# A change to a kernel

A Trainium2 kernel in raw Bass. Each change is traced through the code before it is run; then its result is given, and at the end why.

## The inputs

From the reference program:

~~~python
D_MODEL = 1024
BATCH = 1
SEQ = 512
DEPTH = 1
DEC_BATCH = 8
DEC_SEQ = 4
PAST_LEN = 4096
PAGE_SIZE = 128
SB_HEADS = 8
SB_HEAD_DIM = 64
SB_WIDTH = SB_HEADS * SB_HEAD_DIM
SB_Q_BLOCK = 128
SB_BIAS_INIT = -6.0
HG_HEADS = 8
HG_DK = 64
HG_DV = 64
HG_WIDTH_K = HG_HEADS * HG_DK
HG_WIDTH_V = HG_HEADS * HG_DV
HG_CHUNK = 32
N_GROUPS = 4
EXPERTS_PER_GROUP = 8
N_EXPERTS = N_GROUPS * EXPERTS_PER_GROUP
TOP_K = 2
D_FF_EXPERT = 512
MOE_BLOCK = 64
RMS_EPS = 1e-6
D_IN = 3 * SB_WIDTH + 2 * HG_WIDTH_K + 2 * HG_WIDTH_V + 2 * D_MODEL
kernel_name = "hybrid_stickbreak_hgrn2_hmoe_step"
_drawn_inputs = setup_inputs
def setup_inputs(seed: int = 0) -> dict:
    key = jax.random.key(seed)
    ks = jax.random.split(key, 24)
    f32 = jnp.float32
    n_pages = PAST_LEN // PAGE_SIZE
    n_used = DEC_BATCH * n_pages
    n_pool = n_used + n_used // 4
    def nrm(k, shape, scale):
        return jax.random.normal(k, shape, f32) * scale
    return {
        "x_prompt": nrm(ks[0], (BATCH, SEQ, D_MODEL), 1.0),
        "x_sample": nrm(ks[1], (DEC_BATCH, DEC_SEQ, D_MODEL), 1.0),
        "cache_k": nrm(ks[2], (DEPTH, n_pool, PAGE_SIZE, SB_HEADS, SB_HEAD_DIM), 1.0),
        "cache_v": nrm(ks[3], (DEPTH, n_pool, PAGE_SIZE, SB_HEADS, SB_HEAD_DIM), 1.0),
        "page_table": jax.random.permutation(ks[4], n_pool)[:n_used].reshape(DEC_BATCH, n_pages).astype(jnp.int32),
        "state_hgrn": nrm(ks[5], (DEPTH, DEC_BATCH, HG_HEADS, HG_DK, HG_DV), 0.5),
        "norm1_w": 1.0 + nrm(ks[6], (DEPTH, D_MODEL), 0.01),
        "w_in": nrm(ks[7], (DEPTH, D_MODEL, D_IN), D_MODEL ** -0.5),
        "q_norm_w": 1.0 + nrm(ks[8], (DEPTH, SB_HEAD_DIM), 0.01),
        "k_norm_w": 1.0 + nrm(ks[9], (DEPTH, SB_HEAD_DIM), 0.01),
        "sb_bias": SB_BIAS_INIT + nrm(ks[23], (DEPTH, SB_HEADS), 0.1),
        "lb_logits": nrm(ks[10], (DEPTH + 1, HG_WIDTH_K), 0.1),
        "hg_norm_w": 1.0 + nrm(ks[11], (DEPTH, HG_DV), 0.01),
        "w_branch_a": nrm(ks[12], (DEPTH, SB_WIDTH, D_MODEL), SB_WIDTH ** -0.5),
        "w_branch_b": nrm(ks[13], (DEPTH, HG_WIDTH_V, D_MODEL), HG_WIDTH_V ** -0.5),
        "w_out": nrm(ks[14], (DEPTH, D_MODEL, D_MODEL), D_MODEL ** -0.5),
        "norm2_w": 1.0 + nrm(ks[15], (DEPTH, D_MODEL), 0.01),
        "w_group_router": nrm(ks[16], (DEPTH, D_MODEL, N_GROUPS), D_MODEL ** -0.5),
        "b_group_router": nrm(ks[17], (DEPTH, N_GROUPS), 0.01),
        "w_expert_router": nrm(ks[18], (DEPTH, D_MODEL, N_EXPERTS), D_MODEL ** -0.5),
        "b_expert_router": nrm(ks[19], (DEPTH, N_EXPERTS), 0.01),
        "w_gate_exp": nrm(ks[20], (DEPTH, N_EXPERTS, D_MODEL, D_FF_EXPERT), D_MODEL ** -0.5),
        "w_up_exp": nrm(ks[21], (DEPTH, N_EXPERTS, D_MODEL, D_FF_EXPERT), D_MODEL ** -0.5),
        "w_down_exp": nrm(ks[22], (DEPTH, N_EXPERTS, D_FF_EXPERT, D_MODEL), D_FF_EXPERT ** -0.5),
    }
def setup_inputs(seed=0):
    import zlib
    import numpy as np
    out = dict(_drawn_inputs(seed))
    spreads = {}
    factors = {'norm1_w': 2.885,
     'q_norm_w': 8.0,
     'k_norm_w': 5.229,
     'sb_bias': 13.775,
     'hg_norm_w': 7.348,
     'norm2_w': 3.977,
     'b_group_router': 41.04,
     'b_expert_router': 3.963}
    for name, (base, spread) in spreads.items():
        noise = np.random.default_rng([zlib.crc32(name.encode()), seed]).standard_normal(out[name].shape)
        drawn = base * np.exp(spread * noise) if base else spread * noise
        out[name] = jnp.asarray(drawn.astype(out[name].dtype))
    for name, factor in factors.items():
        out[name] = (out[name] * factor).astype(out[name].dtype)
    return out
~~~

## The kernel

This version passes the check below. Parts that the changes do not touch are left out, as marked.

~~~python
from contextlib import ExitStack
import concourse.bass as bass
from concourse import mybir
F32 = mybir.dt.float32
F32R = mybir.dt.float32r
I32 = mybir.dt.int32
# ... lines 7 to 13 stand in the diff
SEQ = 512
NB = 8
TQ = 4
TS = NB * TQ
T = SEQ + TS
TH = T // 2
NT = 5
ROWS = [P] * 4 + [TS]
H = 8
# ... lines 23 to 29 stand in the diff
CHUNK = 32
NE = 32
NG = 4
EG = NE // NG
FF = 512
FJ = FF // P
BLK = 64
KMAX = T // BLK
NOVF = 2 * T // BLK
NBLK = NE + NOVF
SCALE = float(DH) ** -0.5
EPS = 1e-6
BIG = 1e30
PARTS = 2 * KD * FF + KD * P
# ... lines 44 to 49 stand in the diff
    def __call__(self, ins):
        ins.then_inc(self.sem, 1)
        self.n += 1
    def wait(self):
        self.eng.wait_ge(self.sem, self.base + self.n)
def hybrid_step(nc, a):
    ctx = ExitStack()
    with ctx:
        def sb(name, shape, dt=F32):
            return ctx.enter_context(nc.sbuf_tensor(name, shape, dt))
        signals = {}
        def S(name):
            if name not in signals:
                signals[name] = ctx.enter_context(nc.semaphore(name))
            return signals[name]
        ps = ctx.enter_context(nc.psum_tensor("ps", [P, 8, 512], F32))
# ... lines 66 to 91 left out
        with ExitStack() as mixers:
            hT, osbT, ybT = (mixers.enter_context(nc.sbuf_tensor(name, [P, k, T], F32))
                             for name, k in (("hT", KD), ("osbT", CT), ("ybT", CT)))
            mixers.enter_context(nc.sbuf_tensor("mixers_rest", [P, PARTS - 2 * KD * T], F32))
# ... lines 96 to 99 left out
        arena = sb("arena", [P, ARENA])
# ... lines 101 to 116 left out
        vtok = carve(16640, NT, W)
        hqT = carve(19200, CT, T)
        ftok = carve(21376, NT, W)
        itok = carve(23936, NT, W)
        gT = carve(26496, CT, T)
        A0 = 28672
        xt = carve(A0, NT, D)
        kout = carve(A0 + 5120, NT, W)
        sq = [carve(A0 + 7680, CT, T)] * 2 + [carve(A0, CT, T)]
        rs = [carve(A0 + 9856, CT, T)] * 2 + [carve(A0 + 2176, CT, T)]
        a_z = carve(A0, AZ)
        a_e = carve(A0 + 1280, AZ)
        a_ln = carve(A0 + 2560, AZ)
        a_t = carve(A0 + 3840, AZ)
        a_L = carve(A0 + 8960, AZ)
        a_A = carve(A0 + 5120, 2, AZ)
# ... lines 133 to 142 stand in the diff
        g_e2 = carve(g0 + 3584, W)
        qd = carve(g0 + 4096, CT, P)
        kd = carve(g0 + 4608, CT, P)
        kdec = carve(g0 + 5120, W)
        scm = carve(g0 + 5632, H, P)
        d_kt = carve(0, 2, GP, 512)
        D0 = 4096
        d_z = carve(D0, 2, 128)
        d_e = carve(D0 + 256, 2, 128)
        d_ln = carve(D0 + 512, 2, 128)
        d_t = carve(D0 + 768, 2, 128)
        d_L = carve(D0 + 1024, 2, 128)
        d_R = carve(D0 + 1280, 4, 128)
        d_A = carve(D0 + 1792, 4, 128)
        qblk = carve(D0 + 2304, NB, 32)
        obase = carve(D0 + 2560, CT, 64)
# ... lines 159 to 165 left out
        vring = carve(17664, 4, GP, 512)
        kring = carve(36864, 2, GP, 512)
# ... lines 168 to 171 left out
        wab = [carve(9472, CT, D), carve(13568, CT, D)]
        x2 = carve(17664, NT, D)
        gw = [[carve(25856 + 4096 * i + 2048 * e, KD, 256) for e in range(2)] for i in range(2)]
# ... lines 175 to 199 left out
        w_in = a["w_in"][0].rearrange("(p k) n -> p k n", k=KD)
        w_br = [a[n][0].rearrange("(c p) n -> p c n", p=P) for n in ("w_branch_a", "w_branch_b")]
        CHUNKS = [("cols", qT), ("cols", kT), ("rows", vtok), ("cols", hqT), ("rows", ftok), ("rows", itok),
                  ("cols", gT)]
        JOBS = [(c, j) for c, (kind, _) in enumerate(CHUNKS) for j in range(4 if kind == "cols" else NT)]
# ... lines 205 to 207 left out
        GATE_AT = [7 * 512, 9 * 512]
# ... lines 209 to 215 left out
        a_z_off, a_L_off = A0, A0 + 8960
# ... lines 217 to 236 left out
        def _(sp):
            for i in range(NT):
                sp.dma_start(xt[0:ROWS[i], i, :], x_tok[i]).then_inc(S(f"x_loaded_{i}"), 16)
            for c in range(len(CHUNKS)):
                if c >= 3:
                    sp.wait_ge(S("projected"), CHUNK_END[c - 3])
                sp.dma_start(wring[:, c % 3], w_in[:, :, 512 * c:512 * c + 512]).then_inc(S(f"w_in_{c % 3}"), 16)
# ... lines 244 to 262 left out
            def pages_of(b, g):
                return [sp.value_load(pages[0:1, bass.ds(b * NPAGES + NPAGES - 1 - GP * g - j, 1)],
                                      min_val=0, max_val=a["cache_k"].shape[1] - 1) for j in range(GP)]
            def key_loads(b, g):
                n = b * NGRP + g
                for j, page in enumerate(pages_of(b, g)):
                    if not (isinstance(n, int) and n < 2):
                        sp.wait_ge(S("page_turned"), GP * (n - 2) + j + 1)
                    sp.dma_start(kring[:, g % 2, j, :], a["cache_k"][0, bass.ds(page, 1)].rearrange("a s h d -> (a s) (h d)")
                                 ).then_inc(S(f"cache_k_{g % 2}"), 16)
            def value_loads(b, g):
                n = b * NGRP + g
                numbers = pages_of(b, g)
                if not (isinstance(n, int) and n < 4):
                    sp.wait_ge(S("values_summed"), n - 3)
                for j, page in enumerate(numbers):
                    sp.dma_start(vring[:, g % 4, j, :], a["cache_v"][0, bass.ds(page, 1)].rearrange("a s h d -> (a s) (h d)")
                                 ).then_inc(S(f"cache_v_{g % 4}"), 16)
            def before(b, g, lag):
                return (b, g - lag) if g >= lag else (b - 1, g - lag + NGRP)
# ... lines 283 to 285 left out
            for g in range(2):
                key_loads(0, g)
            sp.wait_ge(S("chunk_states"), 16)
            p_out = a["new_hgrn_prompt"][0, 0].rearrange("(c e) k v -> e k c v", e=2)
            for e in range(2):
                sp.dma_start(p_out[e], state[64 * e:64 * e + 64, 0, :, 64 * e:64 * e + 64]
                             ).then_inc(S("states_stored"), 16)
            sp.wait_ge(S("sample_states"), NB)
            for e in range(2):
                for b in range(NB):
                    sp.dma_start(st_out[e, :, b], state0[64 * e:64 * e + 64, b, :, 64 * e:64 * e + 64]
                                 ).then_inc(S("states_stored"), 16)
            sp.wait_ge(S("yb"), 1)
            sp.wait_ge(S("new_rows"), 4)
            for g in range(2, NGRP):
                value_loads(0, g - 2)
                key_loads(0, g)
            def gate_loads(q):
# ... lines 304 to 319 stand in the diff
            w_out = a["w_out"][0].rearrange("(k p) n -> p k n", p=P)
            k = 0
            for o, n in WO_PARTS:
                if o == WO_PARTS[-1][0]:
                    sp.wait_ge(S("decoded"), NB)
                sp.dma_start(each(arena[:, o:o + D * n], n), w_out[:, k:k + n]).then_inc(S("w_out"), 16)
                k += n
            for q in range(2, KD // 2):
                sp.wait_ge(S("branch_products"), 8 * (q - 1))
                gate_loads(q)
            def expert_rows(n, u):
                if not (isinstance(n, int) and n < 2):
                    sp.wait_ge(S("rows_turned"), n - 1)
                sp.dma_start(xg[0:BLK, u, :], xg_dram[bass.ds(n * BLK, BLK), :]).then_inc(S(f"rows_{u}"), 16)
            def gate_up_weights(n, u):
                late = not (isinstance(n, int) and n < 2)
# ... lines 336 to 343 left out
            def down_weights(n, u):
                if not (isinstance(n, int) and n < 2):
# ... lines 346 to 359 left out
            with sp.Fori(2, NE // 2) as it:
# ... lines 361 to 367 left out
            with sp.Fori(0, NOVF) as i:
# ... lines 369 to 388 left out
        def _(pool):
            chain = Chain(pool, S("pool_chain"))
            def select(v, pattern, op, fill, base, cm):
                chain(nc.gpsimd.affine_select(out=v, in_=v, compare_op=op, fill=fill, base=base, pattern=pattern,
# ... lines 393 to 397 left out
            chain(nc.gpsimd.memset(flat(ybT), 0.0))
# ... lines 399 to 430 left out
            pool.dma_start(xg_dram[0:full * P, :].rearrange("(n p) d -> p n d", p=P),
                           flat(ybT)[:, 0:D].unsqueeze(1).to_broadcast([P, full, D])).then_inc(S("rows_zeroed"), 16)
            pool.dma_start(xg_dram[full * P:NBLK * BLK, :], flat(ybT)[0:NBLK * BLK - full * P, 0:D]
                           ).then_inc(S("rows_zeroed"), 16)
            extra = yg_dram[NE * BLK:NBLK * BLK, :].rearrange("(n p) d -> p n d", p=BLK)
            pool.dma_start(extra, flat(ybT)[0:BLK, 0:D].unsqueeze(1).to_broadcast([BLK, NOVF, D])
# ... lines 437 to 440 left out
            chain(nc.gpsimd.iota(gcol_i, pattern=[[1, NG], [0, EG]], base=0, channel_multiplier=0))
            chain(nc.gpsimd.iota(ecol_i, pattern=[[1, NE]], base=0, channel_multiplier=0))
# ... lines 443 to 467 left out
        def _(pe):
            mm = nc.tensor.matmul
            turn = nc.tensor.transpose
            pe.wait_ge(S("constants"), 1)
            for i, r in enumerate(ROWS):
                pe.wait_ge(S("x_normed"), i + 1)
                for kk in range(2):
                    n = 2 * i + kk
                    if n >= 4:
                        pe.wait_ge(S("hT"), n - 3)
                    for c in range(4):
                        cols = xt[0:r, i, :].rearrange("p (m k) -> p k m", k=KD)[:, 4 * kk + c, :]
                        last = turn(ps[:, 4 + n % 4, P * c:P * c + r], cols, ident[0:r, 0:r])
                    last.then_inc(S("x_turned"), 1)
            pe.wait_ge(S("hT"), 2 * NT)
            def project(n):
                c, j = JOBS[n]
                bank = 4 + 2 * (n % 2)
# ... lines 486 to 489 left out
                for k in range(KD):
                    if CHUNKS[c][0] == "cols":
                        for hf in range(2):
                            last = mm(ps[:, bank + hf, 0:TH], wring[:, c % 3, k, P * j:P * j + P],
                                      hT[:, k, TH * hf:TH * hf + TH], start=k == 0, stop=k == KD - 1)
                    else:
                        last = mm(ps[0:ROWS[j], bank, :], hT[:, k, P * j:P * j + ROWS[j]], wring[:, c % 3, k, :],
                                  start=k == 0, stop=k == KD - 1)
                last.then_inc(S("projected"), 1)
            def head_sums(m):
                pe.wait_ge(S("squares"), m + 1)
                for c in range(CT):
                    if m or c >= 2:
                        pe.wait_ge(S("head_roots"), 4 * m + max(c - 1, 0))
                    for hf in range(2):
                        last = mm(ps[:, 2 * (c % 2) + hf, 0:TH], headones[:, :], sq[m][:, c, TH * hf:TH * hf + TH],
# ... lines 506 to 522 left out
            def attn_scores(h):
# ... lines 524 to 528 left out
                for s in range(4):
                    o = SB_OFF[s]
                    last = mm(ps[:, o // 512, o % 512:o % 512 + SB_LEN[s]], kT[r0:r0 + 64, h // 2, P * s:P * s + P],
                              qT[r0:r0 + 64, h // 2, P * s:SEQ], start=True, stop=True)
                last.then_inc(S("attn_scores"), 1)
            def attn_remain(h):
                pe.wait_ge(S("attn_losses"), h + 1)
                for s in (0, 1, 3, 2):
                    o = SB_OFF[s]
                    bank, c0 = o // 512, o % 512
                    last = mm(ps[:, bank, c0:c0 + SB_LEN[s]], tri_ge[:, :], a_L[:, o:o + SB_LEN[s]],
                              start=True, stop=s == 3)
                    for j in range(s + 1, 4):
                        skip = P * (j - s)
                        last = mm(ps[:, bank, c0 + skip:c0 + SB_LEN[s]], ones[:, :],
                                  a_L[:, SB_OFF[j]:SB_OFF[j] + SB_LEN[j]], start=False, stop=j == 3)
                last.then_inc(S("attn_remains"), 1)
            def attn_values(h):
# ... lines 547 to 550 left out
                for s in range(4):
                    last = mm(ps[r0:r0 + 64, 3, P * s:SEQ], vtok[:, s, DH * h:DH * h + DH],
# ... lines 553 to 567 left out
            for i in range(5):
# ... lines 569 to 577 left out
                for c in range(CT):
                    mm(ps[:, 0, r * c:r * c + r], ftok[0:r, i, P * c:P * c + P], le[0:r, 0:r], start=True, stop=True)
                mm(ps[0:r, 1, :], gt[0:r, 0:r], ftok[0:r, i, :], start=True, stop=True)
# ... lines 581 to 589 left out
                for e in range(2):
                    for c in range(CT):
                        last = mm(ps[0:r, 3 + e, r * c:r * c + r], kd[64 * e:64 * e + 64, c, 0:r],
                                  qd[64 * e:64 * e + 64, c, 0:r], start=True, stop=True)
                last.then_inc(S("hg_scores"), 1)
                if prompt:
                    for k in range(4):
                        for c in range(CT):
                            last = mm(ps[:, KV_BANK[k], P * c:P * c + P], kdec[CHUNK * k:CHUNK * k + CHUNK, P * c:P * c + P],
# ... lines 599 to 601 left out
                for c in range(CT):
                    for e in range(2):
                        mm(ps[64 * e:64 * e + 64, 1, r * c:r * c + r], itok[0:r, i, P * c + 64 * e:P * c + 64 * e + 64],
                           scm[0:r, 4 * e + c, 0:r], start=c == 0, stop=False, skip_group_check=True)
                if prompt:
                    for k in range(4):
# ... lines 608 to 611 left out
                        for c in range(CT):
                            last = mm(ps[:, 1, P * c + CHUNK * k:P * c + CHUNK * k + CHUNK], state[:, (4 * i + k) % 8, c, :],
                                      qd[:, c, CHUNK * k:CHUNK * k + CHUNK], start=False, stop=True, skip_group_check=True)
                    last.then_inc(S("hg_out"), 1)
                else:
                    pe.wait_ge(S("states_loaded"), 32 * NB)
                    for b in range(NB):
                        for c in range(CT):
                            last = mm(ps[:, 1, TS * c + TQ * b:TS * c + TQ * b + TQ], state0[:, b, c, :],
# ... lines 621 to 623 left out
                    for b in range(NB):
                        if b >= 4:
                            pe.wait_ge(S("sample_states"), b - 3)
                        for c in range(CT):
                            last = mm(ps[:, KV_BANK[b % 4], P * c:P * c + P], kdec[0:r, P * c:P * c + P],
                                      ib[0:r, b, P * c:P * c + P], start=True, stop=True)
                        last.then_inc(S("sample_kv"), 1)
            pe.wait_ge(S("sample_states"), NB)
            head_sums(2)
            pe.wait_ge(S("q_blocks"), 1)
            for c in range(CT):
                last = mm(ps[0:TS, 4, 64 * c:64 * c + 64], kT[:, c, SEQ:T], qblk[:, :, 8 * c:8 * c + 8],
                          start=True, stop=True)
            last.then_inc(S("new_products"), 1)
            pe.wait_ge(S("new_rows"), 2)
            mm(ps[0:TS, 5, 0:256], tri_ge[0:TS, 0:TS], n_L[0:TS, :], start=True, stop=True).then_inc(S("new_products"), 1)
            pe.wait_ge(S("new_act"), 4)
            for c in range(CT):
                last = mm(ps[:, 6, 64 * c:64 * c + 64], vtok[0:TS, 4, P * c:P * c + P],
                          n_e[0:TS, 64 * c:64 * c + 64], start=True, stop=True)
            last.then_inc(S("new_products"), 1)
            def turn_keys(b, g, j):
# ... lines 646 to 652 stand in the diff
                last.then_inc(S("page_turned"), 1)
            def page_scores(b, g, j):
                n = b * NGRP + g
                if j == 0:
                    pe.wait_ge(S("kT_act"), 2 * n + 2)
                    pe.wait_ge(S("kT_dve"), 2 * n + 2)
                    if not isinstance(n, int) or n >= 2:
                        pe.wait_ge(S("page_args"), n - 1)
                for c in range(CT):
                    last = mm(ps[:, 4 + g % 2, 32 * j + 8 * c:32 * j + 8 * c + 8], d_kt[:, g % 2, j, P * c:P * c + P],
                              qblk[:, bass.ds(b, 1), 8 * c:8 * c + 8], start=True, stop=True)
                if j == GP - 1:
                    last.then_inc(S("page_scores"), 1)
            def page_remains(b, g):
                n = b * NGRP + g
                pe.wait_ge(S("page_sums"), n + 1)
                mm(ps[:, 4 + g % 2, 128:256], tri_ge[:, :], d_L[:, g % 2, :], start=True, stop=False)
                mm(ps[:, 4 + g % 2, 128:256], ones[:, :], d_R[:, g % 4, :], start=False, stop=True
                   ).then_inc(S("page_remains"), 1)
            def page_values(b, g, j):
                n = b * NGRP + g
# ... lines 674 to 680 stand in the diff
                last = mm(ps[0:32, 6, :], d_A[:, g % 4, 32 * j:32 * j + 32], vring[:, g % 4, j, :],
                          start=g == 0 and j == 0, stop=g == NGRP - 1 and j == GP - 1)
                if j == GP - 1:
                    last.then_inc(S("values_summed"), 1)
            def turn_values(b):
                pe.wait_ge(S("values_out"), b + 1)
                pe.sem_inc(S("pe_passed"), 1)
                for c in range(CT):
                    last = turn(ps[:, 7, 32 * c:32 * c + 32], d_o[0:32, P * c:P * c + P], ident[0:32, 0:32])
                last.then_inc(S("values_turned"), 1)
            def before(b, g, lag):
# ... lines 692 to 739 stand in the diff
                r = ROWS[i]
                if i >= 2:
                    pe.wait_ge(S("x2"), i - 1)
                for k in range(KD):
                    for hf in range(2):
                        last = mm(ps[0:r, 2 * (i % 2) + hf, :], mrg[:, k, P * i:P * i + r], wo[k][:, 512 * hf:512 * hf + 512],
                                  start=k == 0, stop=k == KD - 1)
                last.then_inc(S("mixed"), 1)
            def turn_h2(i):
                r = ROWS[i]
                pe.wait_ge(S("h2"), i + 1)
                if i:
                    pe.wait_ge(S("h2_cols"), i)
                for k in range(KD):
                    cols = h2[0:r, i, :].rearrange("p (m k) -> p k m", k=KD)[:, k, :]
                    last = turn(ps[:, 4 + k // 4, P * (k % 4):P * (k % 4) + r], cols, ident[0:r, 0:r])
                last.then_inc(S("h2_turned"), 1)
            def router(i):
# ... lines 758 to 761 left out
                for k in range(KD):
                    last = mm(ps[0:r, 6, 0:NG + NE], h2T[:, i % 2, k, 0:r], wr[:, k, :], start=k == 0, stop=k == KD - 1)
# ... lines 764 to 774 left out
            for i, r in enumerate(ROWS):
                for j in range(i + 1):
                    lhs = mask_lt[0:r, 0:r] if j == i else ones[0:ROWS[j], 0:r]
                    mm(ps[0:r, 7, NE * i:NE * i + NE], lhs, r_O[0:ROWS[j], NE * j:NE * j + NE], start=j == 0, stop=j == i)
            for j, r in enumerate(ROWS):
                last = mm(ps[0:NE, 6, 0:P], r_O[0:r, NE * j:NE * j + NE], ones[0:r, :], start=j == 0, stop=j == NT - 1)
            last.then_inc(S("list_sums"), 1)
            pe.wait_ge(S("extra_blocks"), 1)
            mm(ps[:, 5, 0:NE], r_ov[0:NE, :], mask_lt[0:NE, 0:NE], start=True, stop=True)
            mm(ps[0:NE, 5, NE:NE + 1], tri_le[0:NE, 0:NE], r_ov[0:NE, 0:1], start=True, stop=True)
            mm(ps[:, 5, NE + 1:NE + 2], ones[0:NE, :], r_ov[0:NE, 0:1], start=True, stop=True
               ).then_inc(S("list_sums"), 1)
            pe.wait_ge(S("extra_after"), 1)
            mm(ps[:, 4, 0:NOVF], ones[0:NE, :], r_ind[0:NE, :], start=True, stop=True).then_inc(S("list_sums"), 1)
            def rows_to_cols(n, u):
                pe.wait_ge(S(f"rows_{u}"), rows_count(n, u))
                if not (isinstance(n, int) and n < 1):
                    pe.wait_ge(S("xg_cols"), n)
                pe.sem_inc(S("pe_passed"), 1)
                for k in range(KD):
                    cols = xg[0:BLK, u, :].rearrange("p (m k) -> p k m", k=KD)[:, k, :]
                    last = turn(ps[:, 0, BLK * k:BLK * k + BLK], cols, ident[0:BLK, 0:BLK])
                last.then_inc(S("rows_turned"), 1)
            def rows_count(n, u):
                return 16 * (n // 2 + 1) if isinstance(n, int) else 16 + (n - u) * 8
            def gate_up(n, u):
                pe.wait_ge(S("xg_split"), n + 1)
                pe.wait_ge(S("w_low"), n + 1)
                if not (isinstance(n, int) and n < 2):
                    pe.wait_ge(S("hidden"), n - 1)
                for k in range(KD):
                    mm(ps[:, 1 + 2 * u, :], xg_parts[:, k, :], w_hi[:, k, :], start=k == 0, stop=False)
                    last = mm(ps[:, 1 + 2 * u, :], xg_parts[:, k, :], w_lo[:, k, :], start=False, stop=k == KD - 1)
                last.then_inc(S("gate"), 1)
                pe.wait_ge(S(f"w_up_exp_{u}"), rows_count(n, u))
                for k in range(KD):
                    last = mm(ps[0:BLK, 2 + 2 * u, :], xgT[:, u, k, :], wuv[u][:, k, :], start=k == 0, stop=k == KD - 1)
                last.then_inc(S("gate_up"), 1)
                pe.wait_ge(S("gate_copied"), n + 1)
                mm(ps[0:BLK, 1 + 2 * u, :], fold[:, :], m_g, start=True, stop=True).then_inc(S("gate_folded"), 1)
            def turn_hidden(n, u):
                pe.wait_ge(S("hidden"), n + 1)
                pe.sem_inc(S("pe_passed"), 1)
                cols = m_hr[0:BLK, u, :].rearrange("p (m j) -> p j m", j=FJ)
                for j in range(FJ):
                    last = turn(ps[:, 7, FJ * BLK * u + BLK * j:FJ * BLK * u + BLK * j + BLK], cols[:, j, :],
                                ident[0:BLK, 0:BLK])
                last.then_inc(S("hidden_turned"), 1)
            def down(n, u):
                pe.wait_ge(S("hidden_cols"), n + 1)
                pe.wait_ge(S(f"w_down_exp_{u}"), rows_count(n, u))
                if not (isinstance(n, int) and n < 1):
                    pe.wait_ge(S("y_act"), n)
                    pe.wait_ge(S("y_dve"), n)
                for hf in range(2):
                    for j in range(FJ):
                        last = mm(ps[0:BLK, 5 + hf, :], m_h[:, u, j, :], wdv[u][:, j, 512 * hf:512 * hf + 512],
# ... lines 832 to 840 left out
            with pe.Fori(1, NE // 2 - 1) as it:
# ... lines 842 to 857 left out
            with pe.Fori(0, NOVF) as i:
                with pe.If(i < novf):
                    pe.wait_ge(S("extra_loaded"), (i + 1) * 64)
                    pe.sem_inc(S("pe_passed"), 1)
                    for k in range(KD):
                        cols = xg[0:BLK, 0, :].rearrange("p (m k) -> p k m", k=KD)[:, k, :]
                        last = turn(ps[:, 0, BLK * k:BLK * k + BLK], cols, ident[0:BLK, 0:BLK])
                    last.then_inc(S("extra_products"), 1)
                    pe.wait_ge(S("extra_dve"), 4 * i + 1)
                    for e, wv in enumerate((wgv[0], wuv[0])):
                        for k in range(KD):
                            last = mm(ps[0:BLK, 1 + e, :], xgT[:, 0, k, :], wv[:, k, :], start=k == 0, stop=k == KD - 1)
# ... lines 870 to 872 left out
                    cols = m_hr[0:BLK, 0, :].rearrange("p (m j) -> p j m", j=FJ)
                    for j in range(FJ):
                        last = turn(ps[:, 7, BLK * j:BLK * j + BLK], cols[:, j, :], ident[0:BLK, 0:BLK])
                    last.then_inc(S("extra_products"), 1)
                    pe.wait_ge(S("extra_dve"), 4 * i + 3)
                    for hf in range(2):
                        for j in range(FJ):
                            last = mm(ps[0:BLK, 5 + hf, :], m_h[:, 0, j, :], wdv[0][:, j, 512 * hf:512 * hf + 512],
# ... lines 881 to 886 left out
        def _(act):
# ... lines 888 to 903 left out
            def projection_out(n):
                c, j = JOBS[n]
                kind, dst = CHUNKS[c]
                bank = 4 + 2 * (n % 2)
                act.wait_ge(S("projected"), n + 1)
                if kind == "cols":
                    fn(each(dst[:, j, :], 2), ps[:, bank:bank + 2, 0:TH], ACT.Copy).then_inc(S("projection_out"), 1)
                else:
                    r = ROWS[j]
                    func, scale = (ACT.Exp, -1.0) if dst is ftok else (ACT.Copy, 1.0)
                    fn(dst[0:r, j, :], ps[0:r, bank, :], func, scale=scale).then_inc(S("projection_out"), 1)
            def head_roots(m):
                for c in range(CT):
# ... lines 917 to 919 left out
                    fn(each(rs[m][:, c, :], 2), ps[:, 2 * (c % 2):2 * (c % 2) + 2, 0:TH], ACT.Sqrt,
# ... lines 921 to 978 left out
            def turned_out(b, g):
                n = b * NGRP + g
                for j in range(2):
                    act.wait_ge(S("page_turned"), 4 * n + j + 1)
                    if not isinstance(n, int) or n >= 2:
                        act.wait_ge(S("page_scores"), n - 1)
                    fn(d_kt[:, g % 2, j, :], ps[:, j, :], ACT.Copy).then_inc(S("kT_act"), 1)
            def softplus_parts(b, g):
                n = b * NGRP + g
                act.wait_ge(S("page_z"), n + 1)
                fn(d_e[:, g % 2, :], d_z[:, g % 2, :], ACT.Abs).then_inc(S("page_softplus"), 1)
                act.wait_ge(S("page_softplus"), 3 * n + 1)
                fn(d_e[:, g % 2, :], d_e[:, g % 2, :], ACT.Exp, scale=-1.0).then_inc(S("page_softplus"), 1)
                act.wait_ge(S("page_softplus"), 3 * n + 2)
                fn(d_ln[:, g % 2, :], d_e[:, g % 2, :], ACT.Ln, bias=1.0).then_inc(S("page_softplus"), 1)
            def page_weights(b, g):
                n = b * NGRP + g
                act.wait_ge(S("page_args"), n + 1)
                if not isinstance(n, int) or n >= 4:
                    act.wait_ge(S("values_summed"), n - 3)
                fn(d_A[:, g % 4, :], d_z[:, g % 2, :], ACT.Exp).then_inc(S("page_weights"), 1)
            def before(b, g, lag):
                return (b, g - lag) if g >= lag else (b - 1, g - lag + NGRP)
            def decode_steps(b):
# ... lines 1003 to 1013 stand in the diff
            for m in range(KD):
                for e, dst in enumerate((m_sa, m_sb)):
                    act.wait_ge(S("branch_products"), 4 * m + e + 1)
                    if m >= 2:
                        act.wait_ge(S("merged"), m - 1)
                    elif m == 0:
                        act.wait_ge(S("decoded"), NB)
                    fn(each(dst[:, m % 2, :], 2), ps[:, 2 * e:2 * e + 2, 0:TH], ACT.Sigmoid).then_inc(S("gates_read"), 1)
            act.wait_ge(S("branch_products"), 4 * KD)
            load(w2r[:, :], a["norm2_w"].to_broadcast([P, D]), "router_inputs")
            act.wait_ge(S("merged"), KD)
            load(wr[:, :, 0:NG], a["w_group_router"][0].rearrange("(p k) n -> p k n", k=KD), "router_inputs")
            load(wr[:, :, NG:NG + NE], a["w_expert_router"][0].rearrange("(p k) n -> p k n", k=KD), "router_inputs")
            act.wait_ge(S("route_zero"), 1)
            load(r_b36[:, 0:NG], a["b_group_router"].to_broadcast([P, NG]), "router_inputs")
# ... lines 1029 to 1049 left out
            def slot_count(n, u):
                return 16 * (n // 2 + 1) if isinstance(n, int) else 16 + (n - u) * 8
            def w_high(n, u):
                act.wait_ge(S(f"w_gate_exp_{u}"), slot_count(n, u))
                if not (isinstance(n, int) and n < 1):
                    act.wait_ge(S("gate"), n)
                for hf in range(2):
                    k = slice(4 * hf, 4 * hf + 4)
                    fn(w_hi[:, k, :], wgv[u][:, k, :], ACT.Copy).then_inc(S("w_high"), 1)
            def gate_out(n, u):
                act.wait_ge(S("gate"), n + 1)
                if not (isinstance(n, int) and n < 1):
                    act.wait_ge(S("gate_folded"), n)
                fn(m_g, ps[:, 1 + 2 * u, :], ACT.Copy).then_inc(S("gate_copied"), 1)
            def silu(n, u):
                act.wait_ge(S("gate_folded"), n + 1)
                if not (isinstance(n, int) and n < 2):
                    act.wait_ge(S("hidden"), n - 1)
                fn(m_s[0:BLK, u, :], ps[0:BLK, 1 + 2 * u, :], ACT.Silu).then_inc(S("silu"), 1)
            def y_out(n, u):
                act.wait_ge(S("down"), n + 1)
                if not (isinstance(n, int) and n < 2):
# ... lines 1072 to 1084 left out
            with act.Fori(1, NE // 2 - 1) as it:
# ... lines 1086 to 1102 left out
            with act.Fori(0, NOVF) as i:
# ... lines 1104 to 1116 left out
        def _(dve):
# ... lines 1118 to 1122 left out
            def turned_x(i, r):
                for kk in range(2):
                    n = 2 * i + kk
                    dve.wait_ge(S("x_turned"), n + 1)
                    v.tensor_tensor(hT[:, 4 * kk:4 * kk + 4, P * i:P * i + r], each(ps[:, 4 + n % 4, :], 4)[:, :, 0:r],
                                    w1c[:, 4 * kk:4 * kk + 4].unsqueeze(2).to_broadcast([P, 4, r]), ALU.mult
                                    ).then_inc(S("hT"), 1)
# ... lines 1130 to 1166 left out
            def attn_pair_out(p):
                dve.wait_ge(S("attn_values"), 2 * p + 2)
                v.tensor_copy(osbT[:, p, 0:SEQ], ps[:, 3, :]).then_inc(S("attn_out"), 1)
# ... lines 1170 to 1231 left out
            def state_update(dst, src, bank, col):
                for c in range(CT):
                    for e in range(2):
                        hs = slice(64 * e, 64 * e + 64)
                        last = stt(out=dst[hs, c, hs], in0=src[hs, c, hs], scalar=g_e[hs, col(c):col(c) + 1],
                                   in1=ps[hs, bank, P * c + 64 * e:P * c + 64 * e + 64], op0=ALU.mult, op1=ALU.add)
                return last
            for i, r in enumerate(ROWS):
# ... lines 1240 to 1243 left out
                cols = slice(P * i, P * i + r)
                v.tensor_tensor(qd[:, :, 0:r], hqT[:, :, cols], each(g_e[:, 0:CT * r], CT), ALU.mult).then_inc(S("decayed"), 1)
# ... lines 1246 to 1264 left out
                v.tensor_copy(ybT[:, :, cols], each(ps[:, 1, 0:CT * r], CT)).then_inc(S("o_read"), 1)
# ... lines 1266 to 1270 left out
            head_squares(2, ybT)
# ... lines 1272 to 1275 left out
            for e in range(2):
                hs = slice(64 * e, 64 * e + 64)
# ... lines 1278 to 1281 left out
            head_scaled(2, ybT, 0)
# ... lines 1283 to 1289 left out
            head_scaled(2, ybT, 1)
# ... lines 1291 to 1302 left out
            head_scaled(2, ybT, 2)
# ... lines 1304 to 1307 left out
            head_scaled(2, ybT, 3)
# ... lines 1309 to 1315 left out
            v.tensor_tensor(flat(ybT), flat(ybT), flat(gT), ALU.mult).then_inc(S("yb"), 1)
            def turned_out(b, g):
                n = b * NGRP + g
                for j in range(2, GP):
                    dve.wait_ge(S("page_turned"), 4 * n + j + 1)
                    if not isinstance(n, int) or n >= 2:
                        dve.wait_ge(S("page_scores"), n - 1)
                    v.tensor_copy(d_kt[:, g % 2, j, :], ps[:, j, :]).then_inc(S("kT_dve"), 1)
            def values_out(b):
                dve.wait_ge(S("values_summed"), (b + 1) * NGRP)
                v.tensor_copy(d_o[0:32, :], ps[0:32, 6, :]).then_inc(S("values_out"), 1)
            def losses(b, g, sums_of=None):
                n = b * NGRP + g
                z, e, t, L = (x[:, g % 2, :] for x in (d_z, d_e, d_t, d_L))
                dve.wait_ge(S("page_scores"), n + 1)
                if not isinstance(n, int) or n >= 2:
                    dve.wait_ge(S("page_weights"), n - 1)
                stt(out=each(z, GP), in0=each(ps[:, 4 + g % 2, 0:128], GP), scalar=SCALE,
                    in1=bias32[:, :].unsqueeze(1).to_broadcast([P, GP, 32]), op0=ALU.mult, op1=ALU.add
                    ).then_inc(S("page_z"), 1)
                if sums_of is not None:
                    values_out(sums_of)
                if g == 0:
                    chain(v.tensor_copy(d_R[:, 0, 0:32], carry0[:, bass.ds(b, 1), :].rearrange("p o c -> p (o c)")))
                dve.wait_ge(S("page_softplus"), 3 * n + 2)
                rounding(e, t)
                dve.wait_ge(S("page_softplus"), 3 * n + 3)
                chain(stt(out=L, in0=z, scalar=0.0, in1=d_ln[:, g % 2, :], op0=ALU.max, op1=ALU.add))
                chain.wait()
                chain(v.tensor_tensor(L, L, t, ALU.add))
                chain.wait()
                R = d_R[:, g % 4, :]
                for j in range(GP - 1):
                    add = v.tensor_tensor(R[:, 32 * j + 32:32 * j + 64], R[:, 32 * j:32 * j + 32], L[:, 32 * j:32 * j + 32],
                                          ALU.add)
                    if j < GP - 2:
                        chain(add)
                        chain.wait()
                add.then_inc(S("page_sums"), 1)
                dve.wait_ge(S("page_sums"), n + 1)
                if g < NGRP - 1:
                    chain(v.tensor_tensor(d_R[:, (g + 1) % 4, 0:32], R[:, 96:128], L[:, 96:128], ALU.add))
            def args(b, g):
                n = b * NGRP + g
                dve.wait_ge(S("page_remains"), n + 1)
                v.tensor_tensor(d_z[:, g % 2, :], d_z[:, g % 2, :], ps[:, 4 + g % 2, 128:256], ALU.subtract
                                ).then_inc(S("page_args"), 1)
            def decoded(b):
                dve.wait_ge(S("values_turned"), b + 1)
                for e in range(2):
                    hs = slice(64 * e, 64 * e + 64)
                    got = ps[hs, 7, 4 * e:4 * e + 160].rearrange("p (c x) -> p c x", c=CT)[:, :, 0:TQ]
                    new = obase[hs, :, :].rearrange("p c (b e q) -> p e c b q", b=NB, e=2)[:, e, :, bass.ds(b, 1), :]
                    out = osbT[hs, :, SEQ:T].rearrange("p c (b q) -> p c b q", b=NB)[:, :, bass.ds(b, 1), :]
                    last = v.tensor_tensor(out, got.unsqueeze(2), new, ALU.add)
                last.then_inc(S("decoded"), 1)
            def before(b, g, lag):
                return (b, g - lag) if g >= lag else (b - 1, g - lag + NGRP)
# ... lines 1374 to 1390 stand in the diff
            losses(NB - 1, NGRP - 1)
            args(NB - 1, NGRP - 1)
            values_out(NB - 1)
            decoded(NB - 1)
            for m in range(KD):
                dve.wait_ge(S("branch_products"), 4 * m + 3)
                dve.wait_ge(S("gates_read"), 2 * m + 2)
                v.tensor_tensor(each(mrg[:, m, :], 2), each(m_sa[:, m % 2, :], 2), ps[:, 4:6, 0:TH], ALU.mult
                                ).then_inc(S("branches_read"), 1)
                dve.wait_ge(S("branch_products"), 4 * m + 4)
                v.tensor_tensor(each(m_sb[:, m % 2, :], 2), each(m_sb[:, m % 2, :], 2), ps[:, 6:8, 0:TH], ALU.mult
                                ).then_inc(S("branches_read"), 1)
                dve.wait_ge(S("branches_read"), 2 * m + 2)
                v.tensor_tensor(mrg[:, m, :], mrg[:, m, :], m_sb[:, m % 2, :], ALU.add).then_inc(S("merged"), 1)
            dve.wait_ge(S("merged"), KD)
# ... lines 1406 to 1430 left out
            def choose(i):
                r = ROWS[i]
                dve.wait_ge(S("logits"), i + 1)
                g, x = slice(0, r), slice(NG, NG + NE)
# ... lines 1435 to 1490 left out
            for i, r in enumerate(ROWS):
                for k in range(2):
                    col = slice(2 * i + k, 2 * i + k + 1)
# ... lines 1494 to 1506 left out
            def cols_out(n, u):
                dve.wait_ge(S("rows_turned"), n + 1)
                if not (isinstance(n, int) and n < 2):
# ... lines 1510 to 1512 left out
                if not (isinstance(n, int) and n < 1):
# ... lines 1514 to 1518 left out
            def w_low(n, u):
                for hf in range(2):
                    k = slice(4 * hf, 4 * hf + 4)
                    dve.wait_ge(S("w_high"), 2 * n + hf + 1)
                    last = v.tensor_tensor(w_lo[:, k, :], wgv[u][:, k, :], w_hi[:, k, :], ALU.subtract)
                last.then_inc(S("w_low"), 1)
            def hidden(n, u):
                dve.wait_ge(S("silu"), n + 1)
                if not (isinstance(n, int) and n < 2):
# ... lines 1528 to 1533 left out
            def y_out(n, u):
                dve.wait_ge(S("down"), n + 1)
                if not (isinstance(n, int) and n < 2):
# ... lines 1537 to 1548 left out
            with dve.Fori(1, NE // 2 - 1) as it:
# ... lines 1550 to 1567 left out
            with dve.Fori(0, NOVF) as i:
# ... lines 1569 to 1587 left out
_INS = ["x_prompt", "x_sample", "cache_k", "cache_v", "page_table", "state_hgrn", "norm1_w", "w_in", "q_norm_w",
# ... lines 1589 to 1611 left out
~~~

## The check

Each version is built for the chip and then run in the instruction-level simulator with its race detector on. The run must end, and the outputs must be finite and agree with the reference within bounds. A version can fail by a data race, a semaphore race, a deadlock, NaN or inf, wrong values, a read of memory that it has not written, or a refusal by the build. The simulator fills memory that was never written with NaN and refuses most reads of bytes that still belong to an earlier tile.

## Change 1, to the kernel above

~~~diff
--- before.py
+++ after.py
@@ -7,7 +7,6 @@
 U32 = mybir.dt.uint32
 ALU = mybir.AluOpType
 ACT = mybir.ActivationFunctionType
-AX_X = mybir.AxisListType.X
 P = 128
 D = 1024
 KD = D // P
@@ -23,7 +22,6 @@
 DH = 64
 CT = H * DH // P
 W = H * DH
-PAGE = 128
 NPAGES = 32
 GP = 4
 NGRP = NPAGES // GP
@@ -44,6 +42,8 @@
 AZ = 1280
 SB_OFF = [0, 512, 1024, 896]
 SB_LEN = [512, 384, 256, 128]
+def first(b):
+    return isinstance(b, int) and b == 0
 class Chain:
     def __init__(self, eng, sem):
         self.eng, self.sem, self.n, self.base = eng, sem, 0, 0
@@ -133,10 +133,10 @@
         state = carve(0, 8, CT, P)
         state0 = carve(4096, NB, CT, P)
         ib = carve(8192, NB, W)
-        g0 = A0
         lbr = carve(A0 + 10240, 2, W)
         lb = carve(A0 + 11264, W)
         oml = carve(A0 + 11776, W)
+        g0 = A0
         ktok = carve(g0 + 2048, W)
         g_e = carve(g0 + 2560, W)
         g_en = carve(g0 + 3072, W)
@@ -304,16 +304,20 @@
                 for e in range(2):
                     c0 = GATE_AT[e] + 256 * q
                     sp.dma_start(gw[q % 2][e], w_in[:, :, c0:c0 + 256]).then_inc(S(f"w_gate_{q % 2}"), 16)
-            with sp.Fori(1, NB) as b:
+            def sequence_loads(b):
                 for g in range(NGRP):
                     value_loads(*before(b, g, 2))
                     key_loads(b, g)
+            sequence_loads(1)
+            with sp.Fori(1, NB // 2) as pair:
+                for u in range(2):
+                    sequence_loads(2 * pair + u)
             for g in (NGRP - 2, NGRP - 1):
                 value_loads(NB - 1, g)
+            gate_loads(0)
             for e in range(2):
                 sp.dma_start(wab[e], w_br[e]).then_inc(S("w_branches"), 16)
-            for q in range(2):
-                gate_loads(q)
+            gate_loads(1)
             sp.wait_ge(S("values_summed"), NB * NGRP)
             for i in range(NT):
                 sp.dma_start(x2[0:ROWS[i], i, :], x_tok[i]).then_inc(S("x_again"), 16)
@@ -646,7 +650,7 @@
                 n = b * NGRP + g
                 if j == 0:
                     pe.wait_ge(S(f"cache_k_{g % 2}"), (b * 4 + g // 2 + 1) * 16 * GP)
-                if g or not isinstance(b, int):
+                if g or not first(b):
                     pe.wait_ge(S("kT_act" if j < 2 else "kT_dve"), 2 * n - 1 + j % 2)
                 for c in range(CT):
                     last = turn(ps[:, j, P * c:P * c + P], kring[:, g % 2, j, P * c:P * c + P], ident[:, :])
@@ -674,7 +678,7 @@
                 if j == 0:
                     pe.wait_ge(S(f"cache_v_{g % 4}"), (b * 2 + g // 4 + 1) * 16 * GP)
                     pe.wait_ge(S("page_weights"), n + 1)
-                    if g == 0 and isinstance(b, int) and b == 0:
+                    if g == 0 and first(b):
                         pe.wait_ge(S("new_rows"), 4)
                     elif g == 0:
                         pe.wait_ge(S("values_out"), b)
@@ -692,48 +696,54 @@
                 return (b, g - lag) if g >= lag else (b - 1, g - lag + NGRP)
             def decode_steps(b):
                 for g in range(NGRP):
-                    if g == 4 and not isinstance(b, int):
+                    if g == 4 and not first(b):
                         turn_values(b - 1)
                     for j in range(GP):
-                        if j == 3 and (g >= 2 or not isinstance(b, int)):
+                        if j == 3 and (g >= 2 or not first(b)):
                             page_remains(*before(b, g, 2))
                         turn_keys(b, g, j)
                         for lag, part in ((1, page_scores), (3, page_values)):
-                            if g >= lag or not isinstance(b, int):
+                            if g >= lag or not first(b):
                                 part(*before(b, g, lag), j)
+            def branch_product(m, e):
+                bank = 2 * e
+                if m:
+                    pe.wait_ge(S("gates_read" if e < 2 else "branches_read"), 2 * m - 1 + e % 2)
+                if e == 0 and m % 2 == 0:
+                    pe.wait_ge(S(f"w_gate_{m // 2 % 2}"), 32 * (m // 4 + 1))
+                for k in range(KD if e < 2 else CT):
+                    for hf in range(2):
+                        cols = slice(TH * hf, TH * hf + TH)
+                        if e < 2:
+                            last = mm(ps[:, bank + hf, 0:TH], gw[m // 2 % 2][e][:, k, P * (m % 2):P * (m % 2) + P],
+                                      hT[:, k, cols], start=k == 0, stop=k == KD - 1)
+                        else:
+                            last = mm(ps[:, bank + hf, 0:TH], wab[e - 2][:, k, P * m:P * m + P],
+                                      (osbT, ybT)[e - 2][:, k, cols], start=k == 0, stop=k == CT - 1)
+                last.then_inc(S("branch_products"), 1)
             pe.wait_ge(S("head_roots"), 3 * CT)
             decode_steps(0)
-            with pe.Fori(1, NB) as b:
-                decode_steps(b)
+            decode_steps(1)
+            with pe.Fori(1, NB // 2) as pair:
+                for u in range(2):
+                    decode_steps(2 * pair + u)
             page_remains(NB - 1, NGRP - 2)
             for j in range(GP):
                 page_scores(NB - 1, NGRP - 1, j)
                 page_values(NB - 1, NGRP - 3, j)
+            branch_product(0, 0)
             page_remains(NB - 1, NGRP - 1)
-            for g in (NGRP - 2, NGRP - 1):
-                for j in range(GP):
-                    page_values(NB - 1, g, j)
+            for j in range(GP):
+                page_values(NB - 1, NGRP - 2, j)
+            branch_product(0, 1)
+            for j in range(GP):
+                page_values(NB - 1, NGRP - 1, j)
             turn_values(NB - 1)
             pe.wait_ge(S("w_branches"), 32)
             pe.wait_ge(S("decoded"), NB)
             for m in range(KD):
-                for e in range(4):
-                    n = 4 * m + e
-                    bank = 2 * (n % 4)
-                    if m:
-                        pe.wait_ge(S("gates_read" if e < 2 else "branches_read"), 2 * m - 1 + e % 2)
-                    if e == 0 and m % 2 == 0:
-                        pe.wait_ge(S(f"w_gate_{m // 2 % 2}"), 32 * (m // 4 + 1))
-                    for k in range(KD if e < 2 else CT):
-                        for hf in range(2):
-                            cols = slice(TH * hf, TH * hf + TH)
-                            if e < 2:
-                                last = mm(ps[:, bank + hf, 0:TH], gw[m // 2 % 2][e][:, k, P * (m % 2):P * (m % 2) + P], hT[:, k, cols],
-                                          start=k == 0, stop=k == KD - 1)
-                            else:
-                                last = mm(ps[:, bank + hf, 0:TH], wab[e - 2][:, k, P * m:P * m + P],
-                                          (osbT, ybT)[e - 2][:, k, cols], start=k == 0, stop=k == CT - 1)
-                    last.then_inc(S("branch_products"), 1)
+                for e in range(0 if m else 2, 4):
+                    branch_product(m, e)
             pe.wait_ge(S("merged"), KD)
             pe.wait_ge(S("w_out"), 16 * len(WO_PARTS))
             def mix(i):
@@ -1003,11 +1013,13 @@
                 for g in range(NGRP):
                     turned_out(b, g)
                     for lag, part in ((2, page_weights), (1, softplus_parts)):
-                        if g >= lag or not isinstance(b, int):
+                        if g >= lag or not first(b):
                             part(*before(b, g, lag))
             decode_steps(0)
-            with act.Fori(1, NB) as b:
-                decode_steps(b)
+            decode_steps(1)
+            with act.Fori(1, NB // 2) as pair:
+                for u in range(2):
+                    decode_steps(2 * pair + u)
             page_weights(NB - 1, NGRP - 2)
             softplus_parts(NB - 1, NGRP - 1)
             page_weights(NB - 1, NGRP - 1)
@@ -1374,17 +1386,20 @@
             def decode_steps(b):
                 for g in range(NGRP):
                     turned_out(b, g)
-                    if g >= 2 or not isinstance(b, int):
+                    if g >= 2 or not first(b):
                         args(*before(b, g, 2))
-                    if g >= 1 or not isinstance(b, int):
-                        losses(*before(b, g, 1), sums_of=b - 1 if g == 2 and not isinstance(b, int) else None)
-                    if g == 4 and not isinstance(b, int):
+                    if g >= 1 or not first(b):
+                        losses(*before(b, g, 1), sums_of=b - 1 if g == 2 and not first(b) else None)
+                    if g == 4 and not first(b):
                         decoded(b - 1)
             decode_steps(0)
             start, per_sequence = chain.base + chain.n, LOSS_CHAIN * NGRP
-            with dve.Fori(1, NB) as b:
-                chain.base, chain.n = start + (b - 1) * per_sequence, 0
-                decode_steps(b)
+            decode_steps(1)
+            with dve.Fori(1, NB // 2) as pair:
+                for u in range(2):
+                    b = 2 * pair + u
+                    chain.base, chain.n = start + (b - 1) * per_sequence, 0
+                    decode_steps(b)
             assert chain.n == per_sequence
             chain.base, chain.n = start + (NB - 1) * per_sequence, 0
             args(NB - 1, NGRP - 2)
~~~

### Trace

1. The diff, hunk by hunk.
 - The constants `AX_X` and `PAGE` are removed, and a helper `first(b)` is added.
 - `g0 = A0` moves down past three carves.
 - SP: `sequence_loads(1)` runs unrolled, then `Fori(1, NB // 2)` does two sequences per trip. `gate_loads(0)` moves ahead of the `wab` loads.
 - PE: `isinstance` guards become `first(b)` in `turn_keys`, `page_values` and `decode_steps`. `branch_product(m, e)` is factored out, and (0,0) and (0,1) are issued early into banks 0-3.
 - ACT and DVE: the same unrolling, with `chain.base` bookkeeping on DVE.

2. Removed names and `g0`. No printed line uses `AX_X` or `PAGE`; the omitted lines cannot be judged. `lbr`, `lb` and `oml` use `A0`, and the first printed use of `g0` is `ktok`, after the new position. No carve address changes.

3. Coverage. `pair` is 1, 2, 3, so b = 2·pair+u gives 2,3, 4,5, 6,7. With 0 and 1 unrolled, all eight sequences run once on each of SP, PE, ACT and DVE. The tail still begins from (7,7).

4. Does b = 1 as a Python int lose any wait?
 - Guards on n: for b = 1, n = 8..15, so `n < 2`, `n < 4` and `n >= 2` all choose the waiting side.
 - `before(1, 0, 2)` gives (0,6), n = 6. `value_loads` then waits for `values_summed` 3, meaning groups 0..2 are consumed, and slot 6 % 4 = 2 last held group 2. That matches.
 - `turn_keys(1,0,0)` has g = 0, but `not first(1)` is true: it waits `kT_act` 15, which is ACT's first increment of group 7, so bank 0 has been read. For j = 2 it waits `kT_dve` 15, bank 2.
 - The key semaphore: (1·4+0+1)·64 = 320; four even groups of sequence 0 give 256, plus 64 for group 8.
 - `page_values(1,0,0)`: `first(1)` is false, so the `elif` waits `values_out` 1 before restarting bank 6. No wait is lost.

5. Does the order of value sums still close for b = 1? On DVE at g = 2, `sums_of` is 0, which is not None, so `values_out(0)` runs and waits for `values_summed` 8. PE finishes `page_values(0,7,3)` at (1, g=2, j=3), after `page_scores(1,1,3)`, which DVE's `losses(1,1)` needs earlier. `turn_values(0)` on PE comes at g = 4 and waits `values_out` 1; DVE has passed it at its g = 2. `decoded(0)` comes at DVE's g = 4. No cycle.

6. The DVE chain. `start` is base+n after sequence 0. `decode_steps(1)` continues with the same base and a growing n, so its waits begin from `start`. It runs losses (0,7),(1,0)..(1,6): one g == 0 copy is added, and the carry add is missing only in (0,7). That is the same mix as any later sequence, `per_sequence` increments. Then b = 2 sets base to start + 1·per_sequence with n = 0, which is the count just reached; b = 3 gives start + 2·per_sequence; b = 7 gives start + 6·per_sequence. After the loop, n holds only the last sequence, so `assert chain.n == per_sequence` is satisfied as for one sequence, and the tail base is start + 7·per_sequence. Consistent.

7. A middle trip, pair 2, u 1, b = 5, n = 40..47. `cache_k_0` at g = 0 waits (20+1)·64 = 1344: 20 earlier even groups, plus this one. `cache_v_0` at g = 0 waits (10+1)·64 = 704: two uses per sequence, 10 before. `pages_of(5, g)` indexes 160+31-4g-j, inside 160..191. Expressions of the form 2·pair+u pass through `bass.ds(b, 1)` and the waits as b alone did. Static slots depend only on g, and 8 is a multiple of 2 and 4, so parity is intact.

8. SP: `gate_loads(0)` before `wab`. Who else owns its bytes? `gw[0]` spans 25856..29952. `vring` ends at 17664+8192 = 25856 and `kring` starts at 36864, so the pending value pages are clear. `gT`, at 26496..28672, is last read by the multiply that signals `yb`, which SP waited for. `scm` and the other `g0` scratch are from the mixer before that. Between old and new positions there was only the pair of `wab` DMAs and no wait, so the preconditions are equal. The Trainium skill's DMA page says two DMAs on one queue are not ordered; here each pair of loads has its own semaphore, waited at its full 32.

9. Early `branch_product(0, 0)`: are banks 0 and 1 free? They were last written by `turn_keys(7,7,0..1)` and read by ACT's copies into `d_kt`. Just before, `page_scores(7,7,0)` on PE waits `kT_act` and `kT_dve` for 2·63+2 = 128. Each gets two increments per group, 64 groups, 128 in total, so every reader of banks 0-3 has completed, including DVE's banks 2 and 3 for (0,1). No later ACT or DVE read of those banks precedes the sigmoids. The Trainium skill's PSUM page reports an error for two engines in one bank and quadrant; DVE's remaining tail reads are banks 4, 5, 6 and 7.

10. Could the start flag disturb the open sum in bank 6? Bank 6 accumulates from `page_values(7,0,0)` to (7,7,3). By the Trainium skill's PSUM page, the clear covers only the 2 KiB bank written. The new groups touch banks 0-3, so bank 6 keeps its bits.

11. Operands. `hT` was filled before projections and PE waited `hT` for 2·NT. `gw[0][0]` and `gw[0][1]` are both covered by the `w_gate_0` wait of 32 in (0,0). (0,1) makes no wait of its own but follows on the same PE queue. `osbT` and `wab` are read only from e = 2, still after `w_branches` 32 and `decoded` 8.

12. Deadlock at the early wait? SP reaches `gate_loads(0)` after `value_loads(7,7)`, which needs `values_summed` 60. PE has by then issued `page_values(7,5,3)`, the 62nd. Those sums need `page_weights` 62, from `page_remains(7,5)`, also issued earlier. So the DMA can start without anything behind the new wait. DVE's `args(7,7)` and `values_out(7)` are only delayed.

13. Consumers. `branch_products` still counts (0,0), (0,1), (0,2), (0,3), then 4m+e+1. ACT's first sigmoid waits 1 and also `decoded` 8 before writing `m_sa`, so an early product does not write into decode scratch. `gate_loads(2)` waits 8, all of m = 0 and 1. For m ≥ 1 the bank 2·e equals the old 2·(n % 4), and the reuse waits are unchanged. Before (0,2) reuses banks 4 and 5, `decoded` 8 follows `args(7,7)` in DVE order.

14. Weighing. Unrolled counts, chain values, slots and bank reuse close. The riskiest new access is PE's write of banks 0-3 before decoding ends; `page_scores` with `kT_act` and `kT_dve` at 128 closes it. What remains is the omitted uses of removed names and the builder's register use in the longer loop body. The forecast is that it passes.

Verdict before the run: it passes the check (chance of passing: 86 in 100).

### Result

The version passed the check.

## Why change 1 passed

A near version failed with a data race:

~~~text
RaceCondition: Single-core race (core 0)
WRITE(arena) without proper synchronization with prior op WRITE(arena) that updates cache_v_2 to 976, but this WRITE only waited on cache_v_2 >= 960. Both are SDMA packets (numbered per (queue, engine) ring, over the whole run, in the order their producers registered them): prior is packets on HWDGE queue of SP (qSPDynamicHW) engines 0,1,2,3,4,5,6,7,8,9,10,11,12,13,14,15 (#555 on engine 0); current is packets on HWDGE queue of SP (qSPDynamicHW) engines 0,1,2,3,4,5,6,7,8,9,10,11,12,13,14,15 (#563 on engine 0): same ring (engine 0), but no packet from #555 up to (not including) #563 carries DMB  [cut]
[cut]
~~~

From that version to this one:

~~~diff
--- before.py
+++ after.py
@@ -315,20 +315,4 @@
             for g in (NGRP - 2, NGRP - 1):
                 value_loads(NB - 1, g)
-            def gate_loads(q):
-                for e in range(2):
-                    c0 = GATE_AT[e] + 256 * q
-                    sp.dma_start(gw[q % 2][e], w_in[:, :, c0:c0 + 256]).then_inc(S(f"w_gate_{q % 2}"), 16)
-            def sequence_loads(b):
-                for g in range(NGRP):
-                    value_loads(*before(b, g, 2))
-                    key_loads(b, g)
-            sequence_loads(1)
-            with sp.Fori(1, NB // 2) as pair:
-                for u in range(2):
-                    sequence_loads(2 * pair + u)
-            for g in (NGRP - 2, NGRP - 1):
-                value_loads(NB - 1, g)
-            for e in range(2):
-                sp.dma_start(wab[e], w_br[e]).then_inc(S("w_branches"), 16)
             gate_loads(0)
             for e in range(2):
~~~

The place closest to breaking is the value ring. `vring` has four slots, and `value_loads` protects a slot only with `sp.wait_ge(S("values_summed"), n - 3)`. That wait is sound only if groups are loaded in rising order, each once. Here `sequence_loads(1)` and the loop over `pair` = 1, 2, 3 cover sequences 1 to 7 once, and the last two groups follow.

The near version repeats that whole block after the final loads. Its second `sequence_loads(1)` starts with `value_loads(0, 6)`: n = 6, slot 2, a wait for `values_summed` 3. That count was met long before, so the wait holds back nothing. The last writer of slot 2 is group (7,6), the 16th use, whose first page raises `cache_v_2` from 960 to 976. SP's strongest earlier wait, `values_summed` 60, implies only that the 15th use, count 960, had landed. Both numbers are in the message. The gap from #555 to #563 is eight, the four pages of (7,6) and four of (7,7), so the pair is likely (7,6) page 0 against the repeated (0,6) page 0.

The deciding rule comes from the message and the Trainium skill's DMA page: a queue does not order the writes of two DMAs; a wait on the completion count does. Issuing each load once keeps n rising, so every wait is fresh.

On a chip. No chip run of this version is shown, and a pass in the simulator leaves that open.

The trace in hindsight. The forecast was right. Step 8 names `scm` among the owners of the bytes of `gw[0]`, but `scm` starts at 28672 + 5632 = 34304, past the end at 29952, which leaves its conclusion as it is. Step 3, which counted each sequence once on every engine, together with step 4, which worked `value_loads` for n = 6 to a wait of 3 and to slot 2, decided the part that the near version breaks. Recounted: key count 320, 1344 and 704 for b = 5, `kT_act` 128, 62nd sum, 25856 to 29952 for `gw[0]`. The pass settles, for the simulator, the doubts about the removed names, the longer loop body and the chain length. Steps 2 and 6 rested partly on left-out lines: other uses of `AX_X` and `PAGE`, and the body of `rounding`.

To carry over. When a loop of ring-buffer loads is unrolled or regrouped, check that each load is issued exactly once and in rising order, because a reuse wait on a running count is already satisfied if an old index comes round again.
